# A change to a kernel

A Trainium2 kernel in Tile. Each change is traced through the code before it is run; then its result is given, and at the end why.

## The inputs

From the reference program:

~~~python
D_MODEL = 1024
BATCH = 1
SEQ = 256
DEPTH = 2
GRID_W = 64
CTX_LEN = 256
SSM_GROUP_CH = 16
SSM_GROUPS = 16
SSM_WIDTH = SSM_GROUPS * SSM_GROUP_CH
SSM_STATE = 64
DT_MIN = 0.001
DT_MAX = 0.1
FNET_GROUPS = 4
FNET_GROUP_CH = 64
FNET_WIDTH = FNET_GROUPS * FNET_GROUP_CH
NA_HEADS = 8
NA_HEAD_DIM = 64
NA_WIDTH = NA_HEADS * NA_HEAD_DIM
WIN_ROWS = 8
WIN_COLS = 16
ROPE_THETA = 10000.0
N_BRANCH = 3
D_FF = 2816
N_MOD = 9
LN_EPS = 1e-6
DN_ALPHA = (2 * DEPTH) ** 0.25
DN_BETA = (8 * DEPTH) ** -0.25
COL_SSM = 0
COL_K = COL_SSM + SSM_WIDTH
COL_V = COL_K + NA_WIDTH
COL_CTX_END = COL_V + NA_WIDTH
COL_FNET = COL_CTX_END
COL_Q = COL_FNET + FNET_WIDTH
COL_GATE = COL_Q + NA_WIDTH
W_IN = COL_GATE + N_BRANCH * D_MODEL
kernel_name = 'hybrid_s5_fnet_natten_macaron_deepnorm'
~~~

The reference program's inputs, by name, type and shape:

~~~text
x: float32 [1, 256, 1024]
c: float32 [1, 1024]
ctx: float32 [1, 256, 1024]
c_ctx: float32 [1024]
w_mod: float32 [2, 1024, 9216]
b_mod: float32 [2, 9216]
ln_g: float32 [2, 3, 1024]
ln_b: float32 [2, 3, 1024]
ffn_w_gate: float32 [2, 2, 1024, 2816]
ffn_w_up: float32 [2, 2, 1024, 2816]
ffn_w_down: float32 [2, 2, 2816, 1024]
w_in: float32 [2, 1024, 5120]
ssm_log_dt: float32 [2, 2, 16]
ssm_a_re: float32 [2, 2, 16, 64]
ssm_a_im: float32 [2, 2, 16, 64]
ssm_b_re: float32 [2, 2, 16, 64, 16]
ssm_b_im: float32 [2, 2, 16, 64, 16]
ssm_c_re: float32 [2, 2, 16, 16, 64]
ssm_c_im: float32 [2, 2, 16, 16, 64]
ssm_d: float32 [2, 256]
ssm_w_glu: float32 [2, 256, 256]
ssm_b_glu: float32 [2, 256]
na_rpb: float32 [2, 8, 15, 31]
w_br_ssm: float32 [2, 256, 1024]
w_br_fnet: float32 [2, 256, 1024]
w_br_na: float32 [2, 512, 1024]
w_out: float32 [2, 1024, 1024]
~~~

## The kernel

This version passes the check below. Parts that the changes do not touch are left out, as marked.

~~~python
from contextlib import ExitStack
import numpy as np
import concourse.bass as bass
import concourse.tile as tile
from concourse import mybir
from concourse.masks import make_identity
F32 = mybir.dt.float32
F32R = mybir.dt.float32r
I32 = mybir.dt.int32
AF = mybir.ActivationFunctionType
OP = mybir.AluOpType
D = 1024
DFF = 2816
NFF = DFF // 128
DEPTH = 2
KT = 8
LN_EPS = 1e-6
ALPHA = (2 * DEPTH) ** 0.25
TT_S = {0: 0, 1: 0, 2: 1, 3: 1}
Z_PR, Z_PI, Z_T, Z_F, Z_RHO, ZN = 0, 36, 72, 200, 208, 212
S_T, S_R, S_C, SN = 512, 1024, 1028, 1604
class Kernel:
    def __init__(self, tc, ctx, I, out):
        self.tc, self.nc, self.I, self.out = tc, tc.nc, I, out
        E = ctx.enter_context
        P = lambda **k: E(tc.tile_pool(**k))
        self.const = P(name="const", bufs=1)
        self.wraw = P(name="wraw", bufs=4)
        self.whl = P(name="whl", bufs=4)
# ... lines 30 to 32 left out
        self.waiting = {}
        self.pds = 0
        self.seam = self.pool(ctx, "seam")
        self.ctxs = ctx.enter_context(ExitStack())
    def h(self, tt):
        return self.hs[tt // 2][:, tt % 2]
    def early(self):
        return self.tc.high_priority(offset=self.tc.cur_priority - self.mark)
    def fixed(self):
        self.order = self.tc.manual_schedule(engines={mybir.EngineType.PE})
        self.order.__enter__()
    def loose(self):
        self.order.__exit__(None, None, None)
    def come(self, tt):
        if tt in self.waiting:
            nxt, xn = self.waiting.pop(tt)
            self.modulate(self.seam, *nxt, tt, xn, dve=0 if tt < 2 else 2)
    def bank(self, name, both=True):
        self.pds += both
        return self.psd.tile([128, 512], F32, name=name, tag="de"[self.pds % 2 if both else 0], bufs=2)
    def ahead(self, ap):
        self.lent = []
        for k in (0, 4):
            raw = self.wraw.tile([128, 1024], F32, name="raw", tag="raw")
            self.nc.sync.dma_start(raw, ap[:, 256 * k:256 * k + 1024])
            hi, lo = self.uhi[:, k:k + 4, 256:], self.ulo[:, k:k + 4, 256:]
            raw = raw.rearrange("p (s c) -> p s c", c=256)
            self.nc.scalar.copy(hi, raw)
            self.nc.vector.tensor_sub(lo, raw, hi.bitcast(F32))
            self.lent.append((hi, lo))
    def pool(self, es, name, side="left"):
        return es.enter_context(self.tc.tile_pool(name=name, bufs=1, reuse_waits="tile", side=side))
    def psum(self, es, **n):
        for k, b in n.items():
            setattr(self, "ps" + k, es.enter_context(self.tc.tile_pool(
                name="ps" + k, bufs=b, space=bass.MemoryType.PSUM, reuse_waits="tile",
                side="right" if k == "g" else "left")))
    def side(self, shape, name):
        pool, tag = self.spare
        if tag == "de":
            self.pds += 1
            return pool.tile(shape, F32, name=name, tag=tag[self.pds % 2], bufs=2)
        return pool.tile(shape, F32, name=name, tag=tag)
    def chunk(self, ap, n=2048, pool=None, bufs=None, tag=None):
# ... lines 77 to 79 left out
        for o in range(0, n, 1024):
            m = min(1024, n - o)
            raw = self.wraw.tile([128, 1024], F32, name="raw", tag="raw")
            nc.sync.dma_start(raw[:, :m], ap[:, o:o + m])
            hi = pool.tile([128, 1024], F32R, name="whi", tag=tag or "whi", bufs=bufs)
            lo = pool.tile([128, 1024], F32R, name="wlo", tag=tag or "wlo", bufs=bufs)
            nc.scalar.copy(hi[:, :m], raw[:, :m])
            nc.vector.tensor_sub(lo[:, :m], raw[:, :m], hi[:, :m].bitcast(F32))
            res.append((hi, lo))
        return res
    def mm3(self, ps, a, b, start, stop):
        mm = self.nc.tensor.matmul
        mm(ps, a[0], b[0], start=start, stop=False)
        mm(ps, a[0], b[1], start=False, stop=False)
        self.last = mm(ps, a[1], b[0], start=False, stop=stop)
    def setup(self, pool):
        nc, I, C = self.nc, self.I, self.const
        X = self.ctxs.enter_context(self.tc.tile_pool(name="ctx", bufs=1, reuse_waits="tile", side="right"))
        self.hs = [P.tile([128, 2, D], F32, name=n) for P, n in ((C, "h"), (X, "hctx"))]
        self.ident = C.tile([128, 128], F32, name="ident")
        make_identity(nc, self.ident)
        self.mhalf = C.tile([128, 1], F32, name="mhalf")
        nc.vector.memset(self.mhalf, -0.5)
        self.gates = {}
        cr = pool.tile([128, KT, 32], F32, name="cr")
        nc.sync.dma_start(cr, I["cT"])
        self.cT = pool.tile([128, KT, 32], F32, name="cTs")
        nc.scalar.activation(self.cT, cr, AF.Silu)
        self.cb = X.tile([128, 2, D], F32, name="cb")
        self.bmT = C.tile([128, DEPTH, 72], F32, name="bmT")
        nc.sync.dma_start(self.bmT, I["b_modT"])
        self.modT = C.tile([128, 48, 2], F32, name="modT", bufs=2)
        self.modT = {0: self.modT}
        self.uhi = C.tile([128, KT, 512], F32R, name="uhi")
        self.ulo = C.tile([128, KT, 512], F32R, name="ulo")
# ... lines 115 to 118 left out
    def mod_first(self, j, pool):
        nc, V = self.nc, self.nc.vector
        ps = self.bank("pm")[:, :256]
        w = []
        for r in range(2):
            w.append(pool.tile([128, 4, 256], F32, name="wm", tag="wm", bufs=6))
# ... lines 125 to 129 left out
        sb = pool.tile([128, 256], F32, name="msb", tag="msb", bufs=2)
# ... lines 131 to 135 left out
        res = self.sm.tile([128, 2, 2], F32, name="mred", tag="mred", bufs=2)
# ... lines 137 to 140 left out
    def modulate_first(self, j, pool, xn):
        nc = self.nc
        pt = self.bank("put")
        for t in range(4):
            nc.tensor.transpose(pt[:, 128 * t:128 * t + 128], xn[t][:, 128 * j:128 * j + 128], self.ident)
        v = pool.tile([128, 512], F32, name="uv", tag="uv", bufs=2)
        for s in range(2):
            cs = slice(256 * s, 256 * s + 256)
            nc.scalar.activation(v[:, cs], pt[:, cs], AF.Identity, bias=self.modT[0][:, j, s:s + 1],
                                 scale=self.modT[0][:, 8 + j, s:s + 1])
        nc.vector.tensor_copy(self.uhi[:, j], v)
        nc.vector.tensor_sub(self.ulo[:, j], v, self.uhi[:, j].bitcast(F32))
    def mod_out(self, l, n, res):
        nc, V = self.nc, self.nc.vector
        i, half = divmod(n, 2)
        bias = self.bmT[:, l, None, 4 * n:4 * n + 4].to_broadcast([128, 2, 4])
# ... lines 157 to 164 left out
        row = self.sm.tile([8, 128], F32, name="grw", tag="grw", bufs=1)
        V.tensor_scalar(row, pt, 1.0 if i == 5 else 0.5, None, op0=OP.mult)
        if (l, i) not in self.gdram:
            self.gdram[l, i] = self.dram.tile([2, D], F32, name=f"gd{l}{i}")
# ... lines 169 to 171 left out
    def mod(self, l, n):
        nc, I = self.nc, self.I
        V = nc.vector
        if l not in self.modT:
            self.modT[l] = self.const.tile([128, 48, 2], F32, name="modT", tag="modT", bufs=2)
        res = self.sm.tile([128, 2, 2, 4], F32, name="mres", tag="mres", bufs=3)
        i, half = divmod(n, 2)
        for b in range(4):
            if not self.mpool:
                raw = self.wraw.tile([128, 1024], F32, name="raw", tag="raw")
# ... lines 182 to 184 left out
            else:
                raw = self.seam.tile([128, 1024], F32, name="mraw", tag="xn", bufs=2)
                nc.gpsimd.dma_start(raw, I["w_modT"][l, n, b])
                raw = raw[:, :512], raw[:, 512:]
                junk = self.seam.tile([128, 512], F32, name="mjunk", tag="uv", bufs=2)
# ... lines 190 to 197 left out
    def bn(self, tt, ch):
        if ch == 0 or tt not in self.bst:
            self.bst[tt] = self.sm.tile([128, 2, 6], F32, name="bst", tag="bst")
        self.nc.vector.bn_stats(self.bst[tt][:, ch], self.h(tt)[:, 512 * ch:512 * ch + 512])
    def rsqrt(self, var, scale):
        nc = self.nc
        v = self.sm.tile([128, 2], F32, name="nv", tag="nv")
        nc.vector.tensor_scalar(v[:, 0:1], var, scale, LN_EPS, op0=OP.mult, op1=OP.add)
        nc.gpsimd.tensor_tensor(v[:, 1:2], v[:, 0:1], self.mhalf, op=OP.pow)
        return v[:, 1:2]
    def row_stats(self, tt):
        mv = self.sm.tile([128, 2], F32, name="mv", tag="mv")
        self.nc.vector.bn_aggr(mv, self.bst.pop(tt))
        return mv[:, 0:1], self.rsqrt(mv[:, 1:2], 1.0)
    def normed(self, pool, tt, nmu, rs, bufs=2):
        nc = self.nc
        xn = pool.tile([128, D], F32, name="xn", tag="xn", bufs=bufs)
        nb = self.sm.tile([128, 1], F32, name="nb", tag="nb")
        nc.vector.tensor_mul(nb, nmu, rs)
        nc.scalar.activation(xn, self.h(tt), AF.Identity, bias=nb, scale=rs)
        return xn
    def modulate(self, pool, l, slot, tt, xn, gs=(0, 1), dve=0):
# ... lines 220 to 222 left out
        for g in gs:
            ps, tag = self.spare
            pt = ps.tile([128, 4, 128], F32, name="put", tag=tag[0], bufs=2 if tag == "de" else None)
            for j in range(4):
                nc.tensor.transpose(pt[:, j], xn[:, 128 * (4 * g + j):128 * (4 * g + j) + 128], self.ident)
            v = pool.tile([128, 4, 128], F32, name="uv", tag="uv", bufs=2)
# ... lines 229 to 239 left out
    def load_gate(self, pool, l, gate, streams):
        nc, r = self.nc, {}
        for s in streams:
            t = pool.tile([128, D], F32, name=f"gbc{s}", tag=f"gbc{s}", bufs=1)
            nc.sync.dma_start(t, self.gdram[l, gate][s:s + 1, :].to_broadcast([128, D]))
            r[s] = t
        return r
    def load_norm(self, pool, l, i):
        nc, I, r = self.nc, self.I, {}
        r["g"] = pool.tile([128, D], F32, name="lng", tag="lng", bufs=1)
        nc.sync.dma_start(r["g"], I["ln_g"][l, i:i + 1].to_broadcast([128, D]))
        r["b"] = pool.tile([128, D], F32, name="lnb", tag="lnb", bufs=1)
        nc.sync.dma_start(r["b"], I["ln_b"][l, i:i + 1].to_broadcast([128, D]))
        return r
    def evac(self, pool, nrm, tt, ch, ps, first, final):
        nc = self.nc
        cs = slice(512 * ch, 512 * ch + 512)
        t = pool.tile([128, 512], F32, name="ev", tag="ev", bufs=2)
        nc.vector.tensor_mul(t, ps, nrm[TT_S[tt]][:, cs])
        hh = self.h(tt)[:, cs]
        if first:
            nc.vector.scalar_tensor_tensor(hh, hh, ALPHA, t, op0=OP.mult, op1=OP.add)
        else:
            nc.vector.tensor_add(hh, hh, t)
        if final:
            self.bn(tt, ch)
    def boundary(self, pool, nrm, tt, nxt):
# ... lines 267 to 269 left out
        xn = self.seam.tile([128, D], F32, name="xn", tag="xn", bufs=2)
        q = sm.tile([128, 3], F32, name="q", tag="q")
# ... lines 272 to 277 left out
        nc.scalar.activation(xn, h, AF.Square, bias=q[:, 1:2], accum_out=q[:, 2:3])
        rs = self.rsqrt(q[:, 2:3], 1.0 / D)
        nb = sm.tile([128, 1], F32, name="nb", tag="nb")
        nc.vector.tensor_mul(nb, q[:, 1:2], rs)
        nc.scalar.activation(xn, h, AF.Identity, bias=nb, scale=rs)
        self.waiting[tt] = nxt, xn
    def ffn(self, l, f, tiles, nxt, mid, nxt_w, begun=None):
        tc, nc, I = self.tc, self.nc, self.I
        T = 128 * len(tiles)
        gate = 2 if f == 0 else 8
        with ExitStack() as es:
# ... lines 289 to 295 left out
            for fh in range(2):
# ... lines 297 to 300 left out
                def hook():
                    for steps, a, b in mid[fh]:
                        if a <= done[0] < b:
                            for i in range(len(steps) * (done[0] - a) // (b - a),
                                           len(steps) * (done[0] + 1 - a) // (b - a)):
                                steps[i]()
                    done[0] += 1
                if n:
                    if lent:
                        with self.early():
                            W, begun = self.gate_load(l, f, range(2))
                            third = [[self.psd.tile([128, 512], F32, name="p" + x, tag="e", bufs=2) for x in "gu"]]
# ... lines 313 to 316 left out
                    if lent:
                        W, _ = self.gate_load(l, f, [2], PS=third)
# ... lines 319 to 321 left out
                for m in range(n, 11):
                    W, PS = self.gate_load(l, f, [11 * fh + m])
# ... lines 324 to 329 left out
                for ch in range(2):
                    self.spare = (self.psg, "g") if not (fh and ch) else (self.psd, "de")
                    last = fh == 1 and ch == 1
                    ps = {t: (self.psg.tile([128, 512], F32, name="pd", tag="g") if last and (t < 2 or nxt[1] != 2) else
                              self.psd.tile([128, 512], F32, name="pd", tag="e", bufs=2) if last else
# ... lines 335 to 338 left out
                    def step(k, t):
                        i = tiles.index(t)
                        hi, lo = ws[k]
                        self.mm3(ps[t], (gt[k][:, 0, 128 * i:128 * i + 128], gt[k][:, 1, 128 * i:128 * i + 128]),
                                 (hi, lo), start=k == 0, stop=k == 10)
# ... lines 344 to 374 left out
    def ffn_last(self, l, f, tiles):
        nc, I = self.nc, self.I
        with ExitStack() as es:
# ... lines 378 to 384 left out
            def load(c):
                ws = self.chunk(I["w_gul"][c], 4096, *((pool, 11, "gT") if c == 2 else ()))
                return [[x.rearrange("p (s c) -> p s c", c=256) for x in w] for w in ws]
            def product(ws, t, ps, k):
                hi, lo = ws[k // 2]
                o = 2 * (k % 2)
                ts = slice(128 * t, 128 * t + 128)
                self.mm3(ps.rearrange("p (s c) -> p s c", c=256), (self.uhi[:, k, ts], self.ulo[:, k, ts]),
                         (hi[:, o:o + 2], lo[:, o:o + 2]), start=k == 0, stop=k == KT - 1)
            def hidden(ps):
                g = bp.tile([128, 256], F32, name="sg", tag="sg", bufs=4)
                nc.scalar.activation(g, ps[:, :256], AF.Silu)
                nc.vector.tensor_mul(g, g, ps[:, 256:])
                return g
            def turn(gs):
                pt = self.psd.tile([128, 2, 256], F32, name="pgt2", tag="d")
                with self.tc.issue_after(self.last.ins):
                    for i in range(2):
                        for t in tiles:
                            nc.tensor.transpose(pt[:, i, 128 * t:128 * t + 128], gs[t][:, 128 * i:128 * i + 128],
                                                self.ident)
                gg = pool.tile([128, 2, 2, 256], F32R, name="gT", tag="gT", bufs=11)
                nc.scalar.copy(gg[:, 0], pt)
                nc.vector.tensor_sub(gg[:, 1], pt, gg[:, 0].bitcast(F32))
                for i in range(2):
                    gt.append([gg[:, x, i] for x in range(2)])
            ready = []
            P = {}
            W = [self.lent, load(1)]
            for t in tiles:
                if t == tiles[-1]:
                    W.append(load(2))
                for c in range(2):
                    P[c, t] = self.psg.tile([128, 512], F32, name="pgu", tag="g")
# ... lines 419 to 423 left out
                    if t == tiles[-1]:
                        ready.append([P[c, t] for t in tiles])
                        if len(ready) > 1:
                            turn(ready.pop(0))
            self.loose()
            for c in range(2, 11):
                ws = W.pop() if c == 2 else load(c)
                ps = [self.psg.tile([128, 512], F32, name="pgu", tag="g") for t in tiles]
                for k in range(KT):
                    for t in tiles:
                        product(ws, t, ps[t], k)
                    if k == 2:
                        turn(ready.pop(0))
                ready.append([hidden(x) for x in ps])
                if nrm is None:
                    nrm = self.load_gate(bp, l, 2 if f == 0 else 8, sorted({TT_S[t] for t in tiles}))
                    nrm |= self.load_norm(bp, l, 0 if f == 0 else 2)
            for ch in range(2):
                ps = {t: (self.psg if ch else self.psd).tile([128, 512], F32, name="pd", tag="gd"[1 - ch])
                      for t in tiles}
                for fh in range(2):
                    last = ch == 1 and fh == 1
                    ws = []
                    def step(k, t):
                        a = gt[11 * fh + k]
                        self.mm3(ps[t], [x[:, 128 * t:128 * t + 128] for x in a], ws[k],
                                 start=fh == 0 and k == 0, stop=fh == 1 and k == 10)
                    for k0, n in ((0, 4), (4, 4), (8, 3)):
                        w = self.chunk(I["w_dn"][l, f, fh, ch, :, k0:k0 + n].rearrange("p k c -> p (k c)"), 512 * n,
                                       *((bp, 2) if last and k0 == 0 else ()))
                        for j in range(n):
                            hi, lo = w[j // 2]
                            o = 512 * (j % 2)
                            ws.append((hi[:, o:o + 512], lo[:, o:o + 512]))
                        if not last:
                            for k in range(k0, k0 + n):
                                for t in tiles:
                                    step(k, t)
                                if ready and k == 1:
                                    turn(ready.pop(0))
                    if last:
                        for t in tiles:
# ... lines 466 to 472 left out
    def lend(self):
        u = [(self.uhi[:, k:k + 4, 256:], self.ulo[:, k:k + 4, 256:]) for k in (0, 4)]
        self.lent = u + [[self.lpool.tile([128, 4, 256], F32R, name="lent", tag="lent", bufs=4) for i in range(2)]
                         for j in range(2)]
        for i, (hi, lo) in enumerate(self.lent):
            raw = self.wraw.tile([128, 1024], F32, name="raw", tag="raw")
            self.nc.sync.dma_start(raw, self.I["w_gul"][0, :, 1024 * i:1024 * i + 1024])
            raw = raw.rearrange("p (s c) -> p s c", c=256)
            self.nc.scalar.copy(hi, raw)
            self.nc.vector.tensor_sub(lo, raw, hi.bitcast(F32))
            yield
    def gate_load(self, l, f, ms, outer=False, PS=None):
        ap = self.I["w_gu"]
        W = {}
        for m, kh in [(m, kh) for kh in range(2) for m in ms] if outer else [(m, kh) for m in ms for kh in range(2)]:
            W[m - ms[0], kh] = lambda m=m, kh=kh: self.chunk(ap[l, f, m, :, 1024 * kh:1024 * kh + 1024], 1024)[0]
        PS = PS or [[self.psg.tile([128, 512], F32, name="p" + x, tag="g") for x in "gu"] for m in ms]
        return (W if outer else {k: w() for k, w in W.items()}), PS
    def gate_mm(self, W, PS, a, b, hook=None, khs=(0, 1), at={}):
# ... lines 492 to 505 left out
    def gate_out(self, pool, PS, T):
        nc, gt = self.nc, []
        for pg, pu in PS:
            sg = pool.tile([128, 512], F32, name="sg", tag="sg", bufs=2)
            nc.scalar.activation(sg[:, :T], pg[:, :T], AF.Silu)
            nc.vector.tensor_mul(sg[:, :T], sg[:, :T], pu[:, :T])
            gg = pool.tile([128, 2, 512], F32R, name="gT", tag="gT", bufs=11)
            nc.scalar.copy(gg[:, 0, :T], sg[:, :T])
            nc.vector.tensor_sub(gg[:, 1, :T], sg[:, :T], gg[:, 0, :T].bitcast(F32))
            gt.append(gg)
        return gt
    def exp_acc(self, W, out, x):
        V = self.nc.vector
        MAGIC = 12582912.0
# ... lines 520 to 538 left out
    def sincos(self, W, sn, cs, x):
        V = self.nc.vector
        MAGIC = 12582912.0
# ... lines 542 to 554 left out
        for i in range(1, 15):
            fact.append(fact[-1] * i)
        a, b = W("ta"), W("tb")
        V.tensor_scalar(a, q, 1 / fact[13], None, op0=OP.mult)
# ... lines 559 to 570 left out
    def zoh(self, stack):
        nc, I = self.nc, self.I
        V, G = nc.vector, nc.vector
        pool = self.pool(stack, "zoh")
        self.zd = self.dram.tile([DEPTH, 8, 128, ZN], F32, name="zd")
        n = 32 * DEPTH
        def W(name, dt=F32, shape=(n,)):
            return pool.tile([128, *shape], dt, name=name, tag=name, bufs=1)
        prm = pool.tile([128, 3, n], F32, name="prm")
        nc.sync.dma_start(prm, I["ssm_a"])
        sgn = pool.tile([128, 1], F32, name="sgn")
        nc.sync.dma_start(sgn, I["sgn"])
        ldt, are, aim = prm[:, 0], prm[:, 1], prm[:, 2]
# ... lines 584 to 605 left out
        def cmul(outr, outi, ar, ai, br, bi, k):
            x = tmp[:, :k]
            b0 = lambda z: z[:, None, :].to_broadcast([128, k, n])
            G.tensor_mul(x, ai, b0(bi))
            G.tensor_mul(outr, ar, b0(br))
            G.tensor_sub(outr, outr, x)
            G.tensor_mul(x, ai, b0(br))
            G.tensor_mul(outi, ar, b0(bi))
            G.tensor_add(outi, outi, x)
# ... lines 615 to 622 left out
        T = {}
# ... lines 624 to 659 left out
            def put(off, src, signed, j=1, es=slice(0, 4)):
                o = pk[:, :, off:off + 4 * j].rearrange("p w (j e) -> p w j e", e=4)[:, :, :, es]
                z = src.rearrange("p j (w e) -> p w j e", e=4)[:, :, :, es]
                if signed:
                    G.tensor_scalar(o, z, sgn, None, op0=OP.mult)
                else:
                    G.tensor_copy(o, z)
# ... lines 667 to 678 left out
    def ssm_params(self, l, units, stack):
        nc, I = self.nc, self.I
        q = {}
        def first():
            pool = q["pool"] = self.pool(stack, f"sp{l}")
            q["nsg"] = pool.tile([128, 1], F32, name="nsg")
            nc.sync.dma_start(q["nsg"], I["nsgn"])
            q["dd"] = pool.tile([64, 8, 16], F32, name="dd")
            dr = pool.tile([64, 8, 16], F32, name="dr", tag="kk", bufs=2)
            for g in range(2):
                nc.sync.dma_start(dr[32 * g:32 * g + 32], I["ssm_d"][l, :, g].to_broadcast([32, 8, 16]))
            eye = pool.tile([64, 16], F32, name="eye")
            nc.vector.tensor_add(eye, self.ident[:64, 0:16], self.ident[:64, 32:48])
            nc.vector.tensor_mul(q["dd"], dr, eye[:, None, :].to_broadcast([64, 8, 16]))
        steps = [first]
        for i, u in enumerate(units):
            def prep(j, u=u):
                if j == 0:
                    q["g"] = self.ssm_prep(l, q["pool"], u, q)
                next(q["g"], None)
            steps.append(lambda prep=prep: prep(0))
            if i:
                steps.append(lambda u=units[i - 1]: self.ssm_s1(l, q["pool"], u, q))
            steps += [lambda prep=prep, j=j: prep(j) for j in (1, 2, 3)]
        return steps + [lambda: self.ssm_s1(l, q["pool"], units[-1], q)]
    def ssm_prep(self, l, pool, u, q):
        nc, I = self.nc, self.I
        G = nc.vector
        T = lambda nm, shape, bufs=1: pool.tile(shape, F32, name=nm, tag=nm, bufs=bufs)
        prm = T("sprm", [128, 4, 4, 16])
        nc.gpsimd.dma_start(prm, I["ssm_bc"][l, u])
        Z = T("zk", [128, ZN])
# ... lines 711 to 747 left out
    def ssm_s1(self, l, pool, u, q):
# ... lines 749 to 758 left out
        kk = pool.tile([64, 15, 16], F32, name="kk", tag="kk", bufs=2)
# ... lines 760 to 763 left out
        self.kd[l, u] = self.dram.tile([16, 2, 240], F32, name=f"kd{l}{u}")
        for g in range(2):
            nc.gpsimd.dma_start(self.kd[l, u][:, g], kk[32 * g:32 * g + 16].rearrange("p b c -> p (b c)"))
        self.sd[l, u] = self.dram.tile([128, SN], F32, name=f"sd{l}{u}")
        nc.scalar.dma_start(self.sd[l, u], st)
    def ssm_s2(self, l, pool, u, U):
        nc = self.nc
        V = nc.vector
        T = lambda nm, shape, bufs=1: pool.tile(shape, F32, name=nm, tag=nm, bufs=bufs)
# ... lines 773 to 782 left out
        H = T("H", [128, 4, 64])
        nc.gpsimd.memset(H[:, 0:2, 32:33], 0.0)
        nc.gpsimd.memset(H[:, 2:4, 63:64], 0.0)
        pv = self.pss.tile([128, 4, 64], F32, name="psv", tag="s")
# ... lines 787 to 807 left out
    def ssm_s3(self, u, q, yh, NR):
# ... lines 809 to 811 left out
        py = self.pss.tile([128, 128], F32, name="psy", tag="s")
# ... lines 813 to 822 left out
    def ssm_stream(self, l, pool, zt, yS, T):
        NR = T // 8
        nc = self.nc
        zv = zt.rearrange("(n s) c -> n s c", s=8)
        self.msk = pool.tile([128, 64], F32, name="msk")
# ... lines 828 to 830 left out
        zr = pool.tile([128, 8, 128], F32, name="zr", tag="ga", bufs=1)
        for hf in range(2):
            nc.sync.dma_start(zr[64 * hf:64 * hf + 64], zv[:, :, 128 * hf:128 * hf + 128])
        Zs = pool.tile([128, 8, 8, 16], F32, name="Zs", tag="yh", bufs=1)
        nc.scalar.copy(Zs, zr.rearrange("n s (g c) -> n g s c", g=8)[:, :, ::-1])
        yield 2
        U = pool.tile([128, 8, 2, 64], F32, name="U", tag="U", bufs=1)
        for i in range(2):
            pu = self.pss.tile([128, 4, 2, 64], F32, name="psu", tag="s")
# ... lines 840 to 843 left out
        yh = pool.tile([128, 8, 128], F32, name="yh", tag="yh", bufs=1)
# ... lines 845 to 852 left out
        w = pool.tile([128, 2, 256], F32, name="wglu", tag="U", bufs=1)
# ... lines 854 to 856 left out
        a = pool.tile([128, 1024], F32, name="ga", tag="ga", bufs=1)[:N2]
# ... lines 858 to 863 left out
        for i in range(2):
            pt = self.pss.tile([128, 4, 128], F32, name="psyt", tag="s")
# ... lines 866 to 872 left out
    def glu(self, l, pool, yS, T, w):
        nc, I = self.nc, self.I
        b = pool.tile([128, 2], F32, name="bglu")
        nc.sync.dma_start(b, I["b_glu"][l])
        nc.vector.tensor_scalar(b, b, 0.5, None, op0=OP.mult)
        pz = [self.pss.tile([128, 512], F32, name="psz", tag="s") for m in range(2)]
# ... lines 879 to 882 left out
        for m in range(2):
            th = pool.tile([128, 512], F32, name="gth", tag="p", bufs=3)
            nc.scalar.activation(th[:, :T], pz[m][:, :T], AF.Tanh, bias=b[:, m:m + 1], scale=0.5)
            nc.vector.scalar_tensor_tensor(yS[:, m, :T], th[:, :T], 1.0, yS[:, m, :T], op0=OP.add, op1=OP.mult)
    def fnet(self, l, pool, yF, T):
        nc, I = self.nc, self.I
        cs = pool.tile([128, 128], F32, name="dft64", tag="rr", bufs=1)
        nc.sync.dma_start(cs, I["dft64"])
        big = self.seam.tile([128, 2, 256], F32, name="dft256", tag="xn", bufs=2)
        nc.sync.dma_start(big, I["dft256"])
        for s in range(T // 256):
            o = 256 * s
            A = self.seam.tile([128, 4, 2, 2, 64], F32, name="fA", tag="xn", bufs=2)
            pa = self.psa.tile([128, 4, 2, 64], F32, name="psf", tag="a")
            for t in range(2):
                for c in range(2):
                    nc.tensor.matmul(pa[:, 2 * t + c], yF[:, c, o + 128 * t:o + 128 * t + 128], cs, start=True, stop=True)
            nc.gpsimd.memset(A[:, :, 1, :, 0::32], 0.0)
            nc.scalar.copy(A[:, :, 0, :, 0:33], pa[:, :, :, 0:33])
            nc.scalar.copy(A[:, :, 0, :, 33:64], pa[:, :, :, 31:0:-1])
            nc.scalar.copy(A[:, :, 1, :, 1:32], pa[:, :, :, 33:64])
            nc.scalar.activation(A[:, :, 1, :, 33:64], pa[:, :, :, 63:32:-1], AF.Copy, scale=-1.0)
            yield 1
            po = self.psa.tile([128, 2, 256], F32, name="pso", tag="a")
            for c in range(2):
                for j, r in enumerate((slice(0, 129), slice(129, 256))):
                    for t in range(2):
                        nc.tensor.matmul(po[:, c, r], A[:, 2 * t + c, j], big[:, t, r], start=t == 0, stop=t == 1)
            y = yF[:, :, o:o + 256]
            nc.scalar.activation(y[:, :, 0:129], po[:, :, 0:129], AF.Copy, scale=1.0 / 128)
            nc.vector.scalar_tensor_tensor(y[:, :, 129:256], po[:, :, 255:128:-1], -1.0 / 128, y[:, :, 127:0:-1],
                                           op0=OP.mult, op1=OP.add)
            nc.vector.scalar_tensor_tensor(y[:, :, 1:128], po[:, :, 129:256], 1.0 / 128, y[:, :, 1:128],
                                           op0=OP.mult, op1=OP.add)
            yield 1
    def rope(self, pool, src, scale):
        nc = self.nc
        dst = pool.tile([128, 256], F32, name="rr", tag="rr", bufs=1)
        x = pool.tile([128, 256], F32, name="rx", tag="rx", bufs=1)
        nc.scalar.activation(dst, src, AF.Copy, scale=scale)
        for i in range(0, 128, 32):
            nc.scalar.activation(x[i:i + 32], src[i ^ 32:(i ^ 32) + 32], AF.Copy, scale=scale)
        nc.gpsimd.tensor_mul(dst, dst, self.rcos)
        nc.vector.tensor_mul(x, x, self.rsin)
        nc.vector.tensor_add(dst, dst, x)
        return dst
    def split(self, hi, lo, src):
        self.nc.scalar.copy(hi, src)
        self.nc.vector.tensor_sub(lo, src, hi.bitcast(F32))
    def scores(self, outs, kk, qq, ks, qs):
        mm = self.nc.tensor.matmul
        for i, (a, b) in enumerate(((0, 0), (0, 1), (1, 0))):
            for hh in range(2):
                r = slice(64 * hh, 64 * hh + 64)
                mm(outs[hh], qq[a][r, qs], kk[b][r, ks], start=i == 0, stop=i == 2)
    def scores_x(self, qt, kk, qq):
        ps = [self.psa.tile([128, 512], F32, name="pss", tag="a") for hh in range(2)]
        self.scores(ps, kk, qq, slice(0, 512), slice(128 * qt, 128 * qt + 128))
        return ps
    def scores_c(self, kk, qq):
        ps = [self.psa.tile([128, 2, 256], F32, name="psc", tag="a") for hh in range(2)]
        for qt in range(2):
            self.scores([x[:, qt] for x in ps], kk, qq, slice(256, 512), slice(256 + 128 * qt, 384 + 128 * qt))
        return ps
    def softmax_x(self, l, pool, h, qt, ps):
        nc, I = self.nc, self.I
        V, sm = nc.vector, self.sm
        bias = pool.tile([128, 256], F32, name="bias", tag="bias", bufs=3)
        nc.sync.dma_start(bias, I["na_bias"][l, h, qt])
        p = pool.tile([128, 512], F32, name="p", tag="p", bufs=3)
        q = sm.tile([128, 6], F32, name="aq", tag="aq")
# ... lines 954 to 963 left out
    def softmax_c(self, pool, ps):
        nc, V = self.nc, self.nc.vector
        p = pool.tile([128, 512], F32, name="pc", tag="p", bufs=3)
        q = self.sm.tile([128, 6], F32, name="ac", tag="aq")
# ... lines 968 to 977 left out
    def transpose_p(self, pool, p, dst):
        nc = self.nc
        pt = self.psa.tile([128, 4, 128], F32, name="ppt", tag="a")
        for i in range(4):
            nc.tensor.transpose(pt[:, i], p[:, 128 * i:128 * i + 128], self.ident)
        nc.scalar.copy(dst, pt)
    def turned(self, pool, src, nm, scale, n):
        nc = self.nc
        hi, lo = (pool.tile([128, 512], F32R, name=nm + x, tag=nm + x, bufs=2) for x in "hl")
        if n == 512:
            nc.scalar.activation(hi[:, 256:], src[:, 256:], AF.Copy, scale=scale)
            nc.vector.scalar_tensor_tensor(lo[:, 256:], src[:, 256:], scale, hi[:, 256:].bitcast(F32),
                                           op0=OP.mult, op1=OP.subtract)
        self.split(hi[:, :256], lo[:, :256], self.rope(pool, src[:, :256], scale))
        return hi, lo
    def attention(self, l, pool, kq, v, yN, T):
        nc = self.nc
        n = 6 if T == 512 else 4
        jobs = [(pair, i, hh) for pair in range(4) for i in range(n // 2) for hh in range(2)]
        PT, PC, P, S = {}, {}, {}, {}
        def first(j):
            pair, i, hh = jobs[j]
            if hh == 0:
                kk, qq = kq[pair, "k"], kq[pair, "q"]
                S[0], S[1] = self.scores_x(i, kk, qq) if i < 2 else self.scores_c(kk, qq)
            P[j] = self.softmax_x(l, pool, 2 * pair + hh, i, S[hh]) if i < 2 else self.softmax_c(pool, S[hh])
        def second(j):
            pair, i, hh = jobs[j]
            if i < 2:
                if i == 0:
                    PT[hh] = self.seam.tile([128, 4, 256], F32, name="PT", tag="xn", bufs=2)
                self.transpose_p(pool, P.pop(j), PT[hh][:, :, 128 * i:128 * i + 128])
            else:
                PC[hh] = self.seam.tile([128, 2, 256], F32, name="PC", tag="uv", bufs=2)
                self.transpose_p(pool, P.pop(j), PC[hh].rearrange("p k (q c) -> p q k c", q=2))
        def pv(pair):
            po = self.psa.tile([128, 512], F32, name="po", tag="a")
            for o, q, m in [(0, PT, 4)] + ([(256, PC, 2)] if T == 512 else []):
                for k in range(m):
                    for hh in range(2):
                        b, c = 64 * hh, 128 * pair + 64 * hh
                        nc.tensor.matmul(po[b:b + 64, o:o + 256], v[:, 4 - m + k, c:c + 64], q[hh][:, k],
                                         start=k == 0, stop=k == m - 1, tile_position=(0, b))
            nc.scalar.copy(yN[:, pair, :T], po[:, :T])
        last, done = len(jobs) - 1, 0
        for j in range(last + 3):
            if done and done % n == 0:
                pv(done // n - 1)
            if 2 <= j <= last + 1:
                second(done)
                done += 1
            if j <= last:
                while (jobs[j][0], "q") not in kq:
                    yield 1
                first(j)
            elif j == last + 1:
                yield 1
                second(done)
                done += 1
            yield 1
    @staticmethod
    def interleave(main, sides):
        live = True
        while live or sides:
            if live:
                live = next(main, 0) is None
            for x in list(sides):
                x[0] -= 1
                if x[0] <= 0 or not live:
                    x[0] = next(x[1], 0)
                    if not x[0]:
                        sides.remove(x)
    def gate_cols(self, l, d, T, stationary):
        self.gates[d] = []
        for b in range(3):
            i, c = divmod(3 * d + b, 2)
            if i not in self.gw:
                self.gw = {i: self.chunk(self.I["w_in"][l, 8 + i])}
            ps = self.psg.tile([128, 512], F32, name="pgg", tag="g")
            self.gates[d].append(ps)
            yield from stationary(self.gw[i], c, T, ps)
    def gate_tanh(self, mo, d, T):
        th = mo.tile([128, 3, T], F32, name="th", tag="th", bufs=512 // T)
        for b, ps in enumerate(self.gates.pop(d)):
            self.nc.scalar.activation(th[:, b], ps[:, :T], AF.Tanh, scale=0.5)
        return th
    def mixer(self, l, tiles, nxt, extra=()):
        nc, I = self.nc, self.I
        T = 128 * len(tiles)
        NR = T // 8
        W = lambda i: self.chunk(I["w_in"][l, i])
        def moving(ws, stores, tps):
            for tp in tps:
                for w, store in zip(ws, stores):
                    ps = self.psg.tile([128, 2, 256], F32, name="pgm", tag="g")
                    for t in range(2):
                        tt = 2 * tp + t
                        cs = slice(128 * tt, 128 * tt + 128)
                        for k in range(KT):
                            hi, lo = w[k // 4]
                            o = 256 * (k % 4)
                            self.mm3(ps[:, t], (self.uhi[:, k, cs], self.ulo[:, k, cs]),
                                     (hi[:, o:o + 256], lo[:, o:o + 256]), start=k == 0, stop=k == 7)
                        if t == 0:
                            yield
                    store(tp, ps)
                    yield
        def tiled(ws, stores, order, at={}):
            pss = {}
            for n, (t, i) in enumerate(order):
                cs = slice(128 * t, 128 * t + 128)
                if t % 2 == 0:
                    pss[t // 2, i] = self.psg.tile([128, 2, 256], F32, name="pgm", tag="g")
                if n in at:
                    self.come(at[n])
                ps = pss[t // 2, i]
                for k in range(KT):
                    hi, lo = ws[i][k // 4]
                    o = 256 * (k % 4)
                    w = [x[:, o:o + 256] if len(x.shape) == 2 else x[:, k % 4] for x in (hi, lo)]
                    self.mm3(ps[:, t % 2], (self.uhi[:, k, cs], self.ulo[:, k, cs]), w,
                             start=k == 0, stop=k == 7)
                if t % 2:
                    stores[i](t // 2, ps)
                yield
        def stationary(w, c, n, ps):
            for k in range(KT):
                hi, lo = w[k // 4]
                o = 256 * (k % 4) + 128 * c
                self.mm3(ps[:, :n], (hi[:, o:o + 128], lo[:, o:o + 128]),
                         (self.uhi[:, k, :n], self.ulo[:, k, :n]), start=k == 0, stop=k == 7)
                if k == 3 and n == 512:
                    yield
            yield
        with ExitStack() as eg:
            self.psum(eg, g=3)
            eo = ExitStack()
            mo = self.pool(eo, f"mo{l}", "right")
            yS = mo.tile([128, 2, 512], F32, name="yS")
            yF = mo.tile([128, 2, 512], F32, name="yF")
            yN = mo.tile([128, 4, 512], F32, name="yN")
            self.gates = {}
            with ExitStack() as es:
                pool = self.pool(es, f"m1{l}")
                self.psum(es, a=3, s=2)
                self.rcos = pool.tile([128, 256], F32, name="rcos")
                nc.sync.dma_start(self.rcos, I["rcos"])
                self.rsin = pool.tile([128, 256], F32, name="rsin")
                nc.sync.dma_start(self.rsin, I["rsin"])
                zt = self.dram.tile([512, 256], F32, name=f"zt{l}")
                v = pool.tile([128, 4, 512], F32, name="v")
                sides, th = [], []
                self.spare = self.pss, "s"
                def turn(kq, pair, ps, x, n):
                    r = self.turned(pool, ps, x, 0.125 if x == "q" else 1.0, n)
                    yield 2
                    kq[pair, x] = r
                    yield 0
                def store_z(tp, ps):
                    z = pool.tile([128, 2, 256], F32, name="zs", tag="p", bufs=3)
                    nc.scalar.copy(z, ps)
                    nc.scalar.dma_start(zt[256 * tp:256 * tp + 256].rearrange("(t p) c -> p t c", p=128), z)
                def store_v(i):
                    return lambda tp, ps: nc.vector.tensor_copy(
                        v[:, 2 * tp:2 * tp + 2, 256 * i:256 * i + 256], ps)
                def main():
                    sides.append([0, self.ssm_stream(l, pool, zt, yS, T)])
                    with self.early():
                        ws = [W(0), W(2), self.lent]
                        to = store_z, store_v(0), store_v(1)
                        for _ in tiled(ws, to, ((0, 2), (0, 0), (0, 1), (1, 2), (1, 0), (1, 1)), {1: 1, 5: 2}):
                            pass
                    yield
                    yield from tiled(ws, to, ((2, 0), (2, 1), (3, 0), (3, 1)), {1: 3})
                    w = W(1)
                    for c in range(2):
                        ps = self.psg.tile([128, 512], F32, name="pgf", tag="g")
                        yield from stationary(w, c, T, ps)
                        nc.scalar.copy(yF[:, c, :T], ps[:, :T])
                    sides.append([1, self.fnet(l, pool, yF, T)])
                    kq = {}
                    sides.append([1, self.attention(l, pool, kq, v, yN, T)])
                    for pair in range(4):
                        if pair == 3:
                            yield from moving([W(3)], [store_v(1)], (1,))
                        w = W(4 + pair)
                        for c, n, x in ((0, 512, "k"), (1, T, "q")):
                            ps = self.psg.tile([128, 512], F32, name="pg" + x, tag="g")
                            yield from stationary(w, c, n, ps)
                            sides.append([1, turn(kq, pair, ps, x, n)])
                    for d in range(512 // T):
                        yield from self.gate_cols(l, d, T, stationary)
                        th.append(self.gate_tanh(mo, d, T))
                    yield from self.gate_cols(l, d + 1, T, stationary)
                self.interleave(main(), sides)
                self.loose()
            with ExitStack() as es:
                outer = self.pool(es, f"m2{l}")
                yT = outer.tile([128, 2, KT, 512], F32R, name="yT")
                with ExitStack() as e2:
                    self.psum(e2, d=5)
                    self.fixed()
                    self.merge(l, self.pool(e2, f"m3{l}"), (yS, yF, yN), yT, T, stationary, mo, th, extra)
                    self.loose()
                eo.close()
                self.mpool = None
                with ExitStack() as e2:
                    pool = self.pool(e2, f"m4{l}")
                    nrm = self.load_gate(pool, l, 5, sorted({TT_S[t] for t in tiles}))
                    nrm |= self.load_norm(pool, l, 1)
                    self.psum(e2, d=3, o=2)
                    self.spare = self.psd, "d"
                    self.fixed()
                    w = [[x for i in range(2) for x in self.chunk(I["w_out"][l, ch, i], 2048, *((pool, 4) if ch else ()))] for ch in range(2)]
                    for t in tiles:
                        ts = slice(128 * t, 128 * t + 128)
                        for ch in range(2):
                            ps = (self.psg if ch else self.pso).tile([128, 512], F32, name="pd", tag="go"[1 - ch])
                            for k in range(KT):
                                hi, lo = w[ch][k // 2]
                                o = 512 * (k % 2)
                                if (t, ch, k) in ((2, 0, 6), (3, 0, 6)):
                                    self.come(t - 2)
                                self.mm3(ps, (yT[:, 0, k, ts], yT[:, 1, k, ts]),
                                         (hi[:, o:o + 512], lo[:, o:o + 512]), start=k == 0, stop=k == 7)
                            if T == 512 and (t, ch) == (0, 1):
                                self.ahead(I["w_gu"][l, 1, 2])
                            self.evac(pool, nrm, t, ch, ps, True, True)
                        if t < 2:
                            self.boundary(pool, nrm, t, nxt)
                    self.mark = self.tc.cur_priority
                    for t in tiles[2:]:
                        self.boundary(pool, nrm, t, nxt)
    def merge(self, l, pool, ys, yT, T, stationary, mo, ths, extra):
        nc, I = self.nc, self.I
        yS, yF, yN = ys
        bh = pool.tile([128, 2, 8, 512], F32R, name="bh")
        wb = self.chunk(I["w_br"][l, 0])
        for j in range(8):
            src = (yS[:, j] if j < 2 else yF[:, j - 2] if j < 4 else yN[:, j - 4])[:, :T]
            sc = 0.5 if j < 2 else 1.0
            nc.scalar.activation(bh[:, 0, j, :T], src, AF.Copy, scale=sc)
            nc.vector.scalar_tensor_tensor(bh[:, 1, j, :T], src, sc, bh[:, 0, j, :T].bitcast(F32),
                                           op0=OP.mult, op1=OP.subtract)
        spans = ((0, 2), (2, 4), (4, 8))
        self.spare, self.mpool = (self.psd, "d"), pool
        lend = self.lend()
        for d in range(KT):
            if d % 2 == 0 and d:
                wb = self.chunk(I["w_br"][l, d // 2])
            if d >= len(ths):
                th = self.gate_tanh(mo, d, T)
            else:
                th = ths[d]
            if T == 256 and 1 <= d <= 4:
                next(lend)
            gates = self.gate_cols(l, d + 1, T, stationary) if len(ths) <= d < KT - 1 else iter(())
            y = self.seam.tile([128, 512], F32, name="ym", tag="uv", bufs=2)
            for b, (j0, j1) in enumerate(spans):
                for _ in range((0, 0, 2)[b] if d % 2 else (1, 0, 0)[b]):
                    for _ in range(T // 256):
                        next(gates, None)
                ps = self.psd.tile([128, 512], F32, name="pdb", tag="d")
                for j in range(j0, j1):
                    hi, lo = wb[j // 4]
                    o = 256 * (j % 4) + 128 * (d % 2)
                    self.mm3(ps[:, :T], (hi[:, o:o + 128], lo[:, o:o + 128]),
                             (bh[:, 0, j, :T], bh[:, 1, j, :T]), start=j == j0, stop=j == j1 - 1)
                t = th[:, b] if b else y[:, :T]
                nc.vector.scalar_tensor_tensor(t, th[:, b], 1.0, ps[:, :T], op0=OP.add, op1=OP.mult)
                if b:
# ... lines 1249 to 1258 left out
    def steps(gens, n):
        return [lambda g=g: next(g, None) for g in gens for i in range(n)]
    def run(self):
        nc = self.nc
        with ExitStack() as ep:
            self.psum(ep, g=4, d=2)
            with ExitStack() as es:
                pool = self.pool(es, "in")
                self.setup(pool)
                def norm(t):
                    nc.sync.dma_start(self.h(t), self.I["hx"][:, t])
                    self.bn(t, 0)
                    self.bn(t, 1)
                    mu, rs = self.row_stats(t)
                    nmu = self.sm.tile([128, 1], F32, name="nmu", tag="nmu")
                    nc.vector.tensor_scalar(nmu, mu, -1.0, None, op0=OP.mult)
                    return self.normed(pool, t, nmu, rs, 4)
                W, PS = self.gate_load(0, 0, range(2), True)
                V = {}
                def load(kh):
                    for c in range(2):
                        V[c, kh] = W[c, kh]()
                def gate(j):
                    for c in range(2):
                        for i in range(2):
                            hi, lo = V[c, j // 4]
                            o = 512 * i + 128 * (j % 4)
                            self.mm3(PS[c][i], (hi[:, o:o + 128], lo[:, o:o + 128]), (self.uhi[:, j], self.ulo[:, j]),
                                     start=j == 0, stop=j == KT - 1)
# ... lines 1288 to 1310 left out
            M = lambda l, a, b: self.steps([self.mod(l, n) for n in range(a, b)], 4)
            def mid(es):
                zs = es.enter_context(ExitStack())
                sp = self.ssm_params(0, range(8), es)
                return ([(self.steps([self.zoh(zs)], 16), 4, 25), (M(0, 4, 6), 4, 22),
                         (sp[:12], 25, 34)],
                        [(M(0, 6, 11), 0, 28), (sp[12:], 0, 20)])
            self.ffn(0, 0, al, (0, 2), mid, self.I["w_in"][0, 3], PS)
        self.mixer(0, al, (0, 4), self.steps([self.mod(0, n) for n in range(11, 16)], 5))
        def mid(es):
            sp = self.ssm_params(1, range(8), es)
            return ([(M(0, 16, 18), 4, 22), (M(1, 0, 2), 22, 34), (sp[:16], 4, 34)],
                    [(M(1, 2, 6), 0, 28), (sp[16:], 0, 22)])
# ... lines 1324 to 1326 left out
        with self.tc.tile_pool(name="lent", bufs=1, reuse_waits="tile", side="right") as self.lpool:
            self.mixer(1, al[:2], (1, 4))
            self.ffn_last(1, 1, al[:2])
def host(inp):
    f = lambda n: np.asarray(inp[n])
    c = np.ascontiguousarray
    A = {}
# ... lines 1334 to 1357 left out
    for p in range(4):
        cols.append(np.concatenate([256 + 128 * p + j, 1536 + 128 * p + j]))
    gates = [2048 + b * D + d * 128 + np.arange(128) for d in range(KT) for b in range(3)]
    cols += [np.concatenate(gates[2 * i:2 * i + 2]) for i in range(12)]
    def stat(m):
        n = m.shape[2] // 256
        return c(m.reshape(DEPTH, KT, 128, n, 256).transpose(0, 3, 2, 1, 4)).reshape(DEPTH, n, 128, 2048)
# ... lines 1365 to 1371 left out
    def cols32(m):
        m = m.reshape(DEPTH, 2, 8, 2, *m.shape[3:])
        return np.swapaxes(m, 1, 2).reshape(DEPTH, 32, *m.shape[4:])
# ... lines 1375 to 1406 left out
    bias = np.where(ok, f("na_rpb")[:, :, dr, dc], np.float32(-1e30))
    A["na_bias"] = c(bias.reshape(DEPTH, 8, 2, 128, 256))
    return A
def kernel(**inputs):
    import concourse.bacc as bacc
    from concourse.bass_utils import run_bass_kernel_spmd
    nc = bacc.Bacc("TRN2", target_bir_lowering=False, num_devices=1)
    arrays = host(inputs)
    I = {n: nc.dram_tensor("in_" + n, a.shape, mybir.dt.from_np(a.dtype), kind="ExternalInput").ap()
         for n, a in arrays.items()}
    out = nc.dram_tensor("out_h", (256, D), F32, kind="ExternalOutput").ap()
    with tile.TileContext(nc) as tc, ExitStack() as ctx:
        Kernel(tc, ctx, I, out).run()
    r = run_bass_kernel_spmd(nc, [{"in_" + n: a for n, a in arrays.items()}], core_ids=[0])
    return np.asarray(r.results[0]["out_h"]).reshape(1, 256, D)
~~~

## The check

Each version is built for the chip and then run in the instruction-level simulator with its race detector on. The run must end, and the outputs must be finite and agree with the reference within bounds. A version can fail by a data race, a semaphore race, a deadlock, NaN or inf, wrong values, a read of memory that it has not written, or a refusal by the build. The simulator fills memory that was never written with NaN and refuses most reads of bytes that still belong to an earlier tile. Tile gives a tile its slot at its first write; tiles of one tag take their slots in the order in which the code first writes them, while other ready work may be reordered; a deadlock over slots is found when the kernel is built.

## Change 1, to the kernel above

~~~diff
--- before.py
+++ after.py
@@ -1149,22 +1149,21 @@
                             pass
                     yield
                     yield from tiled(ws, to, ((2, 0), (2, 1), (3, 0), (3, 1)), {1: 3})
+                    kq = {}
+                    sides.append([1, self.attention(l, pool, kq, v, yN, T)])
+                    for pair in range(4):
+                        w = W(4 + pair)
+                        for c, n, x in ((0, 512, "k"), (1, T, "q")):
+                            ps = self.psg.tile([128, 512], F32, name="pg" + x, tag="g")
+                            yield from stationary(w, c, n, ps)
+                            sides.append([1, turn(kq, pair, ps, x, n)])
+                    yield from moving([W(3)], [store_v(1)], (1,))
                     w = W(1)
                     for c in range(2):
                         ps = self.psg.tile([128, 512], F32, name="pgf", tag="g")
                         yield from stationary(w, c, T, ps)
                         nc.scalar.copy(yF[:, c, :T], ps[:, :T])
                     sides.append([1, self.fnet(l, pool, yF, T)])
-                    kq = {}
-                    sides.append([1, self.attention(l, pool, kq, v, yN, T)])
-                    for pair in range(4):
-                        if pair == 3:
-                            yield from moving([W(3)], [store_v(1)], (1,))
-                        w = W(4 + pair)
-                        for c, n, x in ((0, 512, "k"), (1, T, "q")):
-                            ps = self.psg.tile([128, 512], F32, name="pg" + x, tag="g")
-                            yield from stationary(w, c, n, ps)
-                            sides.append([1, turn(kq, pair, ps, x, n)])
                     for d in range(512 // T):
                         yield from self.gate_cols(l, d, T, stationary)
                         th.append(self.gate_tanh(mo, d, T))
~~~

### Trace

1. Hunk, in diff order. The removed and re-added `kq`, attention side and pair loop move ahead of the `W(1)` product and fnet side. `moving([W(3)], [store_v(1)], (1,))` moves from before pair 3 to after it. Touched: `v[:, 2:4, 256:512]`, `yF`, SBUF tags "rr" (1 slot), seam "xn" (2), "uv" (2); PSUM tags "g" (3), "a" (3); the `wraw`/`whl` rings.

2. Names and shapes. `kq` is set before attention is created, and `w = W(1)` directly precedes its `stationary` calls. No operand or shape changes. Each `yF[:, c, :T]` is copied before the fnet side is appended.

3. Step clock for T = 512, where each pass of `interleave` runs main once and then every side. Let t = 1 be the pass with pair 0's first k half. `stationary` yields twice at n = 512, so a pair takes four passes. Pair p's q turn is appended at t = 5 + 4p. It runs `turned` there, yields 2, and sets `kq[pair, "q"]` at t = 7 + 4p: 7, 11, 15, 19.

4. Attention precedes the turns in `sides`, so it sees pair 0 at t = 8, giving `first(j)` at t = 8 + j. Pair 1 needs j = 6 at t = 14 (set at 11), pair 2 j = 12 at t = 20 (15), pair 3 j = 18 at t = 26 (19). There is no further stall.

5. Can `pv(2)` read `v[:, 2:4, 256:384]` before the late `store_v(1)`? Main runs `moving` at t = 17 (t = 0 half) and t = 18 (second half and store). `pv(2)` runs when `done` is 18, at j = 20, t = 28. The store is written ten passes earlier, so the dependency is tracked read-after-write; this closes.

6. Tag "rr": `dft64` holds the only slot through both fnet trips. The last `rope` is in pair 3's q turn at t = 17. Fnet starts after `W(1)`: c = 0 at t = 19, 20, c = 1 at t = 21, 22, append at t = 23. No rope follows, so this tag is safe.

7. Tag "xn" of seam, 2 slots: `big` and `A` in fnet, `PT[0]` and `PT[1]` in attention. Formerly fnet's four working passes ended before the first PT. Now `second` for pair p, i = 0 runs at j = 6p + 2 and 6p + 3. For pair 2 that is t = 22 (`PT[0]`) and t = 23 (`PT[1]`). Both are last read by `pv(2)` at t = 28.

8. At t = 23 attention runs first, being earlier in `sides`. Fnet then writes `big` by `nc.sync.dma_start(big, I["dft256"])`, and `A` by memset and copies. Both slots belong to pair 2's PT tiles, so `big` and `A` wait for `pv(2)`.

9. Can `pv(2)` run without fnet? At t = 24 attention writes one `ppt` (job 14). Fnet then issues its `po` (name "pso", tag "a"), whose first write is `nc.tensor.matmul(po[:, c, r], A[...], big[:, t, r], ...)`, needing both blocked tiles. Jobs 15, 16 and 17 need `ppt` tiles of the same tag "a" at t = 25, 26, 27, and `pv(2)` needs its own "a" tile at t = 28. Tiles of one tag are first written in code order, so all of these stand behind "pso". `pv(2)` also reads `PC`, filled from jobs 16 and 17.

10. The loop is therefore closed: pso needs `big` and `A`; they need the PT slots; these need `pv(2)`; it needs `ppt`/`po` slots of tag "a" behind pso. The PE manual order, implied by the `self.loose()` after `interleave`, would also hold pso ahead of `pv(2)`; the entering call is in left-out lines, and the tag order alone suffices. DMA and Pool reordering does not help, since the slots are truly owned.

11. Does the clock depend on unseen lines? `ssm_stream` counts separately and does not shift attention. T = 512 rests on `al`, defined in left-out lines; `al[:2]` for the second layer and the `tiles[2:]` branches support four tiles.

12. Weighing: the data order of `v` and the "rr" slot survive. The "xn" slots form a cycle in the first mixer that no schedule avoids, so the build is expected to find a slot deadlock before any simulation.

Verdict before the run: it deadlocks (chance of passing: 4 in 100).

### Result

The version deadlocked.

~~~text
DeadlockException: Deadlock detected!
Tile whi_5773 (needed by I-5775, InstTensorCopy from kernel.py::86) is waiting for a slot of tag 'whi' (without tag= or offset=, a tile's tag is its name) of pool 'whl' (bufs=4); all of that tag's slots are held by whi_5363, whi_5369, whi_5596, whi_5602.
Tile raw_5978 (needed by I-5979, InstDMACopy from kernel.py::83) is waiting for a slot of tag 'raw' (without tag= or offset=, a tile's tag is its name) of pool 'wraw' (bufs=4); all of that tag's slots are held by raw_5771, raw_5777, raw_5893, raw_5899.
Tile bias_5717 (needed by I-5718, InstDMACopy from kernel.py::951) is waiting for a slot of tag 'bias' (without tag= or offset=, a tile's tag is its name) of pool 'm10' (bufs=3); all of that tag's slots are held by bias_5569, bias_5626, bias_5680.
Tile dft256_5422 (needed by I-5423, InstDMACopy from kernel.py::892) is waiting for a slot of tag 'xn' of pool 'seam' (bufs=2); all of that tag's slots are held by PT_5332, PT_5400.
If the tiles on a line above must be live at the same time, raise bufs= for their tag or give some of them another tag.
  line 1417, in kernel: with tile.TileContext(nc) as tc, ExitStack() as ctx:
~~~

## Trying a fix

Step 10, with steps 7 to 9, found this loop: dft256_5422 waits for seam tag "xn", whose 2 slots PT_5332 and PT_5400 hold until a `pv` standing behind "pso". Chaining `fnet` after `attention` breaks it; the whi, raw and bias lines are likely consequences.

~~~diff
--- before.py
+++ after.py
@@ -1151,5 +1151,6 @@
                     yield from tiled(ws, to, ((2, 0), (2, 1), (3, 0), (3, 1)), {1: 3})
                     kq = {}
-                    sides.append([1, self.attention(l, pool, kq, v, yN, T)])
+                    both = self.attention(l, pool, kq, v, yN, T), self.fnet(l, pool, yF, T)
+                    sides.append([1, (x for g in both for x in g)])
                     for pair in range(4):
                         w = W(4 + pair)
@@ -1164,5 +1165,4 @@
                         yield from stationary(w, c, T, ps)
                         nc.scalar.copy(yF[:, c, :T], ps[:, :T])
-                    sides.append([1, self.fnet(l, pool, yF, T)])
                     for d in range(512 // T):
                         yield from self.gate_cols(l, d, T, stationary)
~~~

`fnet` now starts only after `pv(3)` has been emitted, so no later "a" tile is needed to free its "xn" slots. By the step clock attention ends at t = 33, after `yF` is copied at t = 23; with T = 256 it also ends later than the copies. All ropes precede `dft64`. The remaining risk is a hidden slot wait between the moved weight loads, gate banks and the left-out `ssm_stream` lines; "g" keeps its order and count, so passing is likely. Chance of passing: 85 in 100.

The patched version passed the check.

The run confirms that chaining `fnet` behind `attention` ends the slot deadlock in the check; the patched version was not run on a chip. It is a cure. The two generators no longer run side by side, but the moved pairs and the late `W(1)` product stay. The forecast's "attention ends at t = 33" is one pass early: the branch `elif j == last + 1:` yields once more, so `pv(3)` comes at pass 34 and fnet starts at 35.

## Why change 1 failed

The rule that decides the case comes from the check's text: tiles of one tag are first written in code order. A borrower of a shared slot is therefore stuck when the holder's release needs a tile that stands, in its tag, behind one whose first write needs the borrowed slot. Before the change, fnet was appended ahead of attention, and its four working passes ended before any PT tile was written.

On a chip. The build stops while the instructions are being ordered, so no program exists and nothing reaches a chip.

The trace in hindsight. Steps 7 and 9 decided the case and hold on recount: pair 2's PT tiles fall at passes 22 and 23, against fnet's append at 23. Step 9 leaves out the two `psc` tiles that job 16 also takes at pass 24, which does not loosen the loop. The result names pool `m10`, which places the loop in the first mixer; that `al` holds four tiles, on which the pass numbers of step 11 rest, is still in left-out lines. Step 10's PE order rested on an entering call in left-out lines and stays unsettled. Step 5's late `store_v(1)` also stands in the patched version, which passed.

To carry over. When a generator that borrows slots of a shared tag is moved beside another that holds them, list by pass who holds every slot at its first write. Then check whether the holder's release needs a tile of some tag, or a place in a fixed engine order, that stands behind work waiting for the borrowed slot.
